# A change to a kernel

A Trainium2 kernel in raw Bass. Each change is traced through the code before it is run; then its result is given, and at the end why.

## The inputs

From the reference program:

~~~python
D_MODEL = 4096
BATCH = 1
SEQ = 256
DEPTH = 1
MEM_LEN = 256
HEAD_DIM = 128
DIL_GROUPS = ((128, 1), (512, 4), (2048, 16))
ATTN_WIDTH = 3 * D_MODEL // 8
CONV_WIDTH = 3 * D_MODEL // 8
XATTN_WIDTH = D_MODEL // 4
MIX_WIDTH = ATTN_WIDTH + CONV_WIDTH + XATTN_WIDTH
N_ATTN_HEADS = ATTN_WIDTH // HEAD_DIM
HEADS_PER_DIL = N_ATTN_HEADS // len(DIL_GROUPS)
N_XATTN_HEADS = 4
XATTN_HEAD_DIM = XATTN_WIDTH // N_XATTN_HEADS
CONV_K = 3
IN_COLS = 4 * ATTN_WIDTH + 4 * CONV_WIDTH + 2 * XATTN_WIDTH
BLOCK = 128
ROPE_THETA = 10000.0
EPS = 1e-6
NEG_INF = -1e30
kernel_name = "hybrid_dilated_conv_memory_layer"
_drawn_inputs = setup_inputs
def setup_inputs(seed: int = 0) -> dict:
    key = jax.random.key(seed)
    ks = jax.random.split(key, 10)
    f32 = jnp.float32
    x = jax.random.normal(ks[0], (BATCH, SEQ, D_MODEL), f32)
    mem = jax.random.normal(ks[1], (BATCH, MEM_LEN, D_MODEL), f32)
    pre_norm = 1.0 + 0.05 * jax.random.normal(ks[2], (DEPTH, D_MODEL), f32)
    w_in = jax.random.normal(ks[3], (DEPTH, D_MODEL, IN_COLS), f32) * D_MODEL ** -0.5
    conv_w = jax.random.normal(ks[4], (DEPTH, CONV_K, CONV_WIDTH), f32) * CONV_K ** -0.5
    mem_norm = 1.0 + 0.05 * jax.random.normal(ks[5], (DEPTH, D_MODEL), f32)
    w_mem_kv = jax.random.normal(ks[6], (DEPTH, D_MODEL, 2 * XATTN_WIDTH), f32) * D_MODEL ** -0.5
    w_out = jax.random.normal(ks[7], (DEPTH, MIX_WIDTH, D_MODEL), f32) * MIX_WIDTH ** -0.5
    post_norm = 1.0 + 0.05 * jax.random.normal(ks[8], (DEPTH, D_MODEL), f32)
    return {"x": x, "mem": mem, "pre_norm": pre_norm, "w_in": w_in, "conv_w": conv_w,
            "mem_norm": mem_norm, "w_mem_kv": w_mem_kv, "w_out": w_out,
            "post_norm": post_norm}
def setup_inputs(seed=0):
    import zlib
    import numpy as np
    out = dict(_drawn_inputs(seed))
    spreads = {}
    factors = {'mem_norm': 8.0}
    for name, (base, spread) in spreads.items():
        noise = np.random.default_rng([zlib.crc32(name.encode()), seed]).standard_normal(out[name].shape)
        drawn = base * np.exp(spread * noise) if base else spread * noise
        out[name] = __import__('jax').numpy.asarray(drawn.astype(out[name].dtype))
    for name, factor in factors.items():
        out[name] = (out[name] * factor).astype(out[name].dtype)
    return out
~~~

## The kernel

This version passes the check below. Parts that the changes do not touch are left out, as marked.

~~~python
import concourse.bass as bass
from concourse import mybir
from contextlib import ExitStack
F32 = mybir.dt.float32
F32R = mybir.dt.float32r
ALU = mybir.AluOpType
ACT = mybir.ActivationFunctionType
AX_X = mybir.AxisListType.X
P = 128
D = 4096
HALVES = 2
TOK = 256
KT = D // P
COLS = 512
RING = 4
CH = 16
MEM_CHUNKS = D // COLS
ATTN_W = CONV_W = 3 * D // 8
X_W = D // 4
HEAD = 128
XHEAD = 256
DILS = 3
HPG = COLS // HEAD
XPG = COLS // XHEAD
KEYS = P + TOK
TAPS = 3
EPS = 1e-6
SCALE = float(HEAD) ** -0.5
XSCALE = float(XHEAD) ** -0.5
LOWEST = -3.0e38
G_MEM, G_X, G_ATTN, G_CONV, G_OUT, G_END = 0, 4, 8, 20, 32, 40
COL_X = 4 * ATTN_W + 4 * CONV_W
OUT_ORDER = [(j + 12) % CH for j in range(CH)]
IN_ORDER = list(range(CH))
Y_CONV, Y_X = ATTN_W // P, (ATTN_W + CONV_W) // P
FIRST_ITEMS = [("mem", 0)]
for _m in range(1, MEM_CHUNKS):
    FIRST_ITEMS += [("mem", _m), ("w", 2 * _m - 2), ("w", 2 * _m - 1)]
FIRST_ITEMS += [("w", CH - 2), ("w", CH - 1)]
MEM_AT = [FIRST_ITEMS.index(("mem", _m)) for _m in range(MEM_CHUNKS)]
OUT_COLS = 1024
OUT_PIECES = D // OUT_COLS
PE_CUT = 8
EW_CUT = 12
V_PRE, V_MEM, V_CONV = 0, KT, 2 * KT
N_VEC = 2 * KT + TAPS * CONV_W // P
def hybrid_layer(nc, x, mem, pre_norm, w_in, conv_w, mem_norm, w_mem_kv, w_out, post_norm,
                 ident_in, rope_local, rope_q, rope_mem, masks, out):
    x_t = x.rearrange("a (h p) d -> p (a h) d", p=P)
    mem_t = mem.rearrange("a (h p) d -> p (a h) d", p=P)
    out_t = out.rearrange("a (h p) d -> p (a h) d", p=P)
    w_in_t = w_in.rearrange("a (c t p) n -> p (a c) t n", t=2, p=P)
    w_mem_t = w_mem_kv.rearrange("a (c t p) n -> p (a c) t n", t=2, p=P)
    w_out_t = w_out.rearrange("a (c t p) n -> p (a c) t n", t=2, p=P)
    with ExitStack() as ctx:
        KB = 1024
        base = -(-nc.sbuf_base // 64) * 64
        def at(name, kb, shape, dt=F32):
            return nc.alloc_sbuf_tensor_at(name, shape, dt, offset=base + int(kb * KB))
        x_hi = at("x_hi", 0, [P, KT, TOK], F32R)
        x_lo = at("x_lo", 32, [P, KT, TOK], F32R)
        y_norm = at("y_norm", 0, [P, HALVES, D])
        x_res = at("x_res", 32, [P, HALVES, D])
        y_hi = at("y_hi", 64, [P, KT, TOK], F32R)
        y_lo = at("y_lo", 96, [P, KT, TOK], F32R)
# ... lines 66 to 77 left out
        sig = at("sig", 116, [P, HALVES, COLS])
        raw = at("raw", 128, [P, RING, 2, COLS])
        w_hi = at("w_hi", 144, [P, RING, 2, COLS], F32R)
        w_lo = at("w_lo", 160, [P, RING, 2, COLS], F32R)
        mk_t = at("mk_t", 176, [P, 2 * 4, TOK])
        mv_s = at("mv_s", 184, [P, HALVES, 2, COLS])
        att = at("att", 176, [P, DILS, HALVES, COLS])
        conv_p = at("conv_p", 188, [P, HALVES, COLS])
        x_raw = at("x_raw", 192, [P, HALVES, COLS])
        conv_y = at("conv_y", 192, [P, 4, TOK])
        rot = at("rot", 196, [P, HALVES, COLS])
        b_s = at("b_s", 196, [P, HALVES, COLS])
        rot2 = at("rot2", 200, [P, COLS])
        g_post = at("g_post", 176, [P, D])
        ident = at("ident", 202, [P, P])
        vecs = at("vecs", 202.5, [P, N_VEC])
        cs_mem = at("cs_mem", 203, [P, 2, HALVES, XHEAD // 2])
        vec_rows = at("vec_rows", 205, [N_VEC, P])
        st = at("st", 207, [P, 192])
        squares = at("squares", 205, [P, HALVES, COLS], mybir.dt.bfloat16)
        mem_sq, x_sq, y_sq = (st[:, o:o + 16].rearrange("p (h c) -> p h c", h=2) for o in (0, 16, 32))
        row_sum, row_ms, row_rms = st[:, 48:50], st[:, 50:52], st[:, 52:54]
        mem_rstd, x_rstd, x_nrstd, y_rstd = (st[:, o:o + 2] for o in (54, 56, 58, 60))
# ... lines 101 to 104 left out
        acc = ctx.enter_context(nc.psum_tensor("acc", [P, 2, HALVES, COLS], F32))
        work = ctx.enter_context(nc.psum_tensor("work", [P, 4, COLS], F32))
        def sem(name):
            return ctx.enter_context(nc.semaphore(name))
        raw_landed = [sem(f"raw_landed{s}") for s in range(RING)]
        slot_seen = sem("slot_seen")
        hi_ready, lo_ready, chunks_used = sem("hi_ready"), sem("lo_ready"), sem("chunks_used")
        acc_free = [sem("acc_free0"), sem("acc_free1")]
        const_landed, mem_tab_landed, tab_landed = sem("const_landed"), sem("mem_tab_landed"), sem("tab_landed")
        mask_landed, post_landed = sem("mask_landed"), sem("post_landed")
        vecs_turned, vecs_ready = sem("vecs_turned"), sem("vecs_ready")
        x_landed, x_turned, x_hi_ready, x_lo_ready = (
            sem("x_landed"), sem("x_turned"), sem("x_hi_ready"), sem("x_lo_ready"))
        rms_step, rstd_ready = sem("rms_step"), sem("rstd_ready")
        rot_step, rot_ready, turned, turned_copied = (
            sem("rot_step"), sem("rot_ready"), sem("turned"), sem("turned_copied"))
        max_ready, sum_kept = sem("max_ready"), sem("sum_kept")
        scored, masked, neg_ready, exp_ready = sem("scored"), sem("masked"), sem("neg_ready"), sem("exp_ready")
        inv_ready = sem("inv_ready")
        probs_turned, probs_copied, mixed = sem("probs_turned"), sem("probs_copied"), sem("mixed")
        z_exp, gate_step, gated = sem("z_exp"), sem("gate_step"), sem("gated")
        fin_turned, fin_hi, fin_lo = sem("fin_turned"), sem("fin_hi"), sem("fin_lo")
        fac_min = sem("fac_min")
        fac_step, fac_exp, fac_ready, att_scaled = (
            sem("fac_step"), sem("fac_exp"), sem("fac_ready"), sem("att_scaled"))
        p_turned, tap2_ready, tap1_ready, conv_ready, y_mul = (
            sem("p_turned"), sem("tap2_ready"), sem("tap1_ready"), sem("conv_ready"), sem("y_mul"))
        tile_done = sem("tile_done")
        sq_ready, y_ready, out_ready, out_landed = (
            sem("sq_ready"), sem("y_ready"), sem("out_ready"), sem("out_landed"))
        def chunk_no(n, j):
            return n * CH + (MEM_CHUNKS + j)
        def group_done(n):
            return n * CH + (MEM_CHUNKS + CH)
        def halves_out(n, par, halves):
            return n + (2 - par + halves)
        block = ctx.enter_context(nc.Block())
        @block.sync
        def _(sp):
            for c, (kind, m) in enumerate(FIRST_ITEMS):
                if c >= RING:
                    sp.wait_ge(lo_ready, c - (RING - 1))
                source = mem_t[:, :, m * COLS:(m + 1) * COLS] if kind == "mem" else w_mem_t[:, m, :, 0:COLS]
                sp.dma_start(raw[:, c % RING], source).then_inc(raw_landed[c % RING], 16)
            def load_group(n, weights, col, order):
                for j in range(CH):
                    s = j % RING
                    sp.wait_ge(lo_ready, chunk_no(n, j) - (RING - 1))
                    sp.sem_inc(slot_seen, 1)
                    sp.dma_start(raw[:, s], weights[:, order[j], :, bass.ds(col, COLS)]
                                 ).then_inc(raw_landed[s], 16)
            for n, col in ((1, X_W), (2, COLS), (3, X_W + COLS)):
                load_group(n, w_mem_t, col, IN_ORDER)
            with sp.Fori(0, 2) as i:
                load_group(i * 2 + G_X, w_in_t, i * COLS + COL_X, IN_ORDER)
                load_group(i * 2 + (G_X + 1), w_in_t, i * COLS + (COL_X + X_W), IN_ORDER)
            with sp.Fori(0, DILS) as i:
                for part in range(4):
                    load_group(i * 4 + (G_ATTN + part), w_in_t, i * COLS + part * ATTN_W, IN_ORDER)
            with sp.Fori(0, 3) as i:
                for step, part in enumerate((0, 2, 1, 3)):
                    load_group(i * 4 + (G_CONV + step), w_in_t,
                               i * COLS + (4 * ATTN_W + part * CONV_W), IN_ORDER)
            with sp.Fori(0, 8) as i:
                load_group(i + G_OUT, w_out_t, i * COLS, OUT_ORDER)
            pieces = 0
            for h in range(HALVES):
                for q in range(OUT_PIECES):
                    pieces += 1
                    sp.wait_ge(out_ready, pieces)
                    sp.dma_start(out_t[:, h, q * OUT_COLS:(q + 1) * OUT_COLS],
                                 y_norm[:, h, q * OUT_COLS:(q + 1) * OUT_COLS]).then_inc(out_landed, 16)
            sp.wait_ge(out_landed, 16 * pieces)
        @block.gpsimd
        def _(pool_q):
            pool_q.dma_start(cs_mem[:], rope_mem).then_inc(mem_tab_landed, 16)
            for m in range(MEM_CHUNKS):
                if m > 0:
                    pool_q.wait_ge(x_lo_ready, m)
                pool_q.dma_start(x_raw[:], x_t[:, :, m * COLS:(m + 1) * COLS]).then_inc(x_landed, 16)
            pool_q.wait_ge(chunks_used, group_done(G_X - 1))
            pool_q.dma_start(cs_q[:], rope_q).then_inc(tab_landed, 16)
            pool_q.dma_start(cs_local[:], rope_local).then_inc(tab_landed, 16)
            pool_q.dma_start(mask[:], masks[0]).then_inc(mask_landed, 16)
            for g in range(1, DILS):
                pool_q.wait_ge(masked, 4 * g)
                pool_q.dma_start(mask[:], masks[g]).then_inc(mask_landed, 16)
            pool_q.wait_ge(chunks_used, group_done(G_OUT - 1))
            pool_q.dma_start(x_res[:], x_t).then_inc(post_landed, 16)
            pool_q.wait_ge(fin_lo, 16)
            pool_q.dma_start(g_post[:], post_norm.partition_broadcast(P)).then_inc(post_landed, 16)
        @block.tensor
        def _(pe):
            def turn_piece(src, banks, done):
                for t in range(4):
                    for h in range(HALVES):
                        last = nc.tensor.transpose(
                            work[:, banks[t // 2], (t % 2) * TOK + h * P:(t % 2) * TOK + (h + 1) * P],
                            src[:, h, t * P:(t + 1) * P], ident[:])
                last.then_inc(done, 1)
            def chunks(n, par, first, last, hi, lo, order=IN_ORDER):
                for j in range(first, last):
                    s = j % RING
                    if j == 0:
                        pe.wait_ge(acc_free[par], halves_out(n, par, 0))
                    if order is OUT_ORDER and j == CH - 2:
                        pe.wait_ge(fin_lo, 16)
                    product(chunk_no(n, j), s, j, order[j], par, hi, lo)
            def product(c, s, j, rows, par, hi, lo, halves=range(HALVES), used=True):
                pe.wait_ge(hi_ready, c + 1)
                pe.wait_ge(lo_ready, c + 1)
                for t in range(2):
                    k = 2 * rows + t
                    for h in halves:
                        into, tok = acc[:, par, h], slice(h * P, (h + 1) * P)
                        start, stop = j == 0 and t == 0, j == CH - 1 and t == 1
                        nc.tensor.matmul(into, hi[:, k, tok], w_hi[:, s, t], start=start, stop=False)
                        nc.tensor.matmul(into, hi[:, k, tok], w_lo[:, s, t], start=False, stop=False)
                        mm = nc.tensor.matmul(into, lo[:, k, tok], w_hi[:, s, t], start=False, stop=stop)
                if used:
                    mm.then_inc(chunks_used, 1)
                return mm
            def turn_x(m):
                pe.wait_ge(x_landed, m * 16 + 16)
                turn_piece(x_raw, (2, 3), x_turned)
            def turn_rotated(r, banks):
                pe.wait_ge(rot_ready, r * 4 + 4)
                turn_piece(rot, banks, turned)
            def turn_final(src, banks, ready, count):
                pe.wait_ge(ready, count)
                turn_piece(src, banks, fin_turned)
            pe.wait_ge(const_landed, 64)
            nc.tensor.transpose(work[:, 0, 0:N_VEC], vec_rows[:], ident[0:N_VEC, 0:N_VEC]).then_inc(vecs_turned, 1)
            pe.wait_ge(vecs_ready, 1)
            for c, (kind, m) in enumerate(FIRST_ITEMS):
                if kind == "mem":
                    pe.wait_ge(raw_landed[c % RING], 16 * (c // RING + 1))
                    if m >= 2:
                        pe.wait_ge(lo_ready, MEM_AT[m - 2] + 1)
                    turn_piece(raw[:, c % RING], (0, 1) if m % 2 == 0 else (2, 3), chunks_used)
                else:
                    product(c, c % RING, m, m, 0, y_hi, y_lo)
            chunks(1, 1, 0, 1, y_hi, y_lo)
            turn_x(0)
            chunks(1, 1, 1, 4, y_hi, y_lo)
            turn_rotated(0, (0, 1))
            chunks(1, 1, 4, 7, y_hi, y_lo)
            turn_x(1)
            chunks(1, 1, 7, 11, y_hi, y_lo)
            turn_x(2)
            chunks(1, 1, 11, CH, y_hi, y_lo)
            chunks(2, 0, 0, 1, y_hi, y_lo)
            turn_x(3)
            chunks(2, 0, 1, 6, y_hi, y_lo)
            turn_x(4)
            chunks(2, 0, 6, 11, y_hi, y_lo)
            turn_x(5)
            chunks(2, 0, 11, CH, y_hi, y_lo)
            chunks(3, 1, 0, 1, y_hi, y_lo)
            turn_x(6)
            chunks(3, 1, 1, 4, y_hi, y_lo)
            turn_rotated(1, (0, 1))
            chunks(3, 1, 4, 9, y_hi, y_lo)
            turn_x(7)
            chunks(3, 1, 9, CH, y_hi, y_lo)
            pe.wait_ge(x_lo_ready, MEM_CHUNKS)
            chunks(G_X, 0, 0, PE_CUT, x_hi, x_lo)
            with pe.Fori(0, 2) as i:
                chunks(i * 2 + G_X, 0, PE_CUT, CH, x_hi, x_lo)
                n = i * 2 + (G_X + 1)
                chunks(n, 1, 0, 4, x_hi, x_lo)
                turn_rotated(i + 2, (0, 1))
                chunks(n, 1, 4, 6, x_hi, x_lo)
                pe.wait_ge(turned_copied, i * 2 + 6)
                for hd in range(XPG):
                    for q in range(HALVES):
                        for d in range(2):
                            mm = nc.tensor.matmul(
                                work[:, 2 + hd, q * TOK:(q + 1) * TOK],
                                q_t[:, 2 * hd + d, q * P:(q + 1) * P],
                                mk_t[:, bass.ds(i * 4 + (2 * hd + d), 1), :].rearrange("p a b -> p (a b)"),
# ... lines 286 to 288 left out
                for hd in range(XPG):
                    pe.wait_ge(exp_ready, i * 4 + (2 * hd + 2))
                    for kk in range(HALVES):
                        for q in range(HALVES):
# ... lines 293 to 296 left out
                chunks(n, 1, 8, 10, x_hi, x_lo)
                pe.wait_ge(probs_copied, i * 2 + 2)
                pe.wait_ge(acc_free[1], halves_out(G_X - 1, 1, 2))
                for q in range(HALVES):
                    for hd in range(XPG):
# ... lines 302 to 314 left out
            with pe.Fori(0, DILS) as i:
# ... lines 316 to 322 left out
                chunks(n + 2, 0, 4, 6, x_hi, x_lo)
                pe.wait_ge(turned_copied, i * 4 + 12)
                for hd in range(HPG):
                    nc.tensor.matmul(work[:, hd, 0:P], q_t[:, hd, 0:P], k_t[:, hd, 0:P],
# ... lines 327 to 330 left out
                for hd in range(HPG):
                    pe.wait_ge(exp_ready, i * 8 + (2 * hd + 10))
                    nc.tensor.transpose(work[:, hd, 0:P], probs[:, hd, 0:P], ident[:])
                    for kk in range(2):
# ... lines 335 to 338 left out
                chunks(n + 3, 1, 0, 5, x_hi, x_lo)
                pe.wait_ge(probs_copied, i * 4 + 8)
                pe.wait_ge(acc_free[0], halves_out(n + 2, 0, 2))
                for hd in range(HPG):
                    nc.tensor.matmul(work[:, 0, hd * HEAD:(hd + 1) * HEAD], probs_t[:, hd, 0:P],
# ... lines 344 to 355 left out
            def convolution(i, hi, lo, order):
                n = i * 4 + G_CONV
                chunks(n, 0, PE_CUT, CH, x_hi, x_lo)
                chunks(n + 1, 1, 0, 6, x_hi, x_lo)
                pe.wait_ge(att_scaled, i * 2 + 2)
                turn_piece(att_y, (0, 1), fin_turned)
                chunks(n + 1, 1, 6, CH, x_hi, x_lo)
                chunks(n + 2, 0, 0, 4, x_hi, x_lo)
                pe.wait_ge(acc_free[1], halves_out(n + 1, 1, 2))
                turn_piece(conv_p, (0, 1), p_turned)
                chunks(n + 2, 0, 4, CH, x_hi, x_lo)
# ... lines 367 to 372 left out
            convolution(2, y_hi, y_lo, OUT_ORDER)
            with pe.Fori(0, 3) as i:
                n = i * 2 + G_OUT
                chunks(n, 0, PE_CUT, CH, y_hi, y_lo, OUT_ORDER)
                chunks(n + 1, 1, 0, CH, y_hi, y_lo, OUT_ORDER)
                chunks(n + 2, 0, 0, PE_CUT, y_hi, y_lo, OUT_ORDER)
            chunks(G_END - 2, 0, PE_CUT, CH, y_hi, y_lo, OUT_ORDER)
            last = G_END - 1
            chunks(last, 1, 0, CH - RING, y_hi, y_lo, OUT_ORDER)
            for h in range(HALVES):
                for j in range(CH - RING, CH):
                    mm = product(chunk_no(last, j), j % RING, j, OUT_ORDER[j], 1, y_hi, y_lo, halves=[h], used=False)
                mm.then_inc(tile_done, 1)
        @block.scalar
        def _(act):
            def hi(n, first, last):
                for j in range(first, last):
                    s = j % RING
                    act.wait_ge(raw_landed[s], n * (16 * CH // RING) + 16 * ((MEM_CHUNKS + j) // RING + 1))
                    act.wait_ge(chunks_used, chunk_no(n, j) - (RING - 1))
                    nc.scalar.activation(w_hi[:, s], raw[:, s], ACT.Copy).then_inc(hi_ready, 1)
            def square_piece(m, src, sq):
                for h in range(HALVES):
                    nc.scalar.activation(squares[:, h], src[:, h], ACT.Square, accum_out=sq[:, h, m:m + 1])
            def split_piece(dst_hi, banks, gain, tile, done):
                for t in range(4):
                    last = nc.scalar.activation(
                        dst_hi[:, bass.ds(tile + t, 1), :].rearrange("p a b -> p (a b)"),
                        work[:, banks[t // 2], (t % 2) * TOK:(t % 2 + 1) * TOK], ACT.Copy,
                        scale=vecs[:, bass.ds(tile + (gain + t), 1)])
                last.then_inc(done, 1)
            def split_x(m):
                act.wait_ge(x_turned, m + 1)
                square_piece(m, x_raw, x_sq)
                split_piece(x_hi, (2, 3), V_PRE, m * 4, x_hi_ready)
            def copy_turned(r, banks, dst):
                act.wait_ge(turned, r + 1)
                for b in range(2):
                    nc.scalar.activation(dst[:, 2 * b:2 * b + 2], work[:, banks[b]].rearrange("p (a b) -> p a b", a=2),
                                         ACT.Copy).then_inc(turned_copied, 1)
            def evacuate(n, par, dst, rstd):
                act.wait_ge(chunks_used, group_done(n))
                for h in range(HALVES):
                    nc.scalar.activation(dst[h], acc[:, par, h], ACT.Copy, scale=rstd[:, h:h + 1]
                                         ).then_inc(acc_free[par], 1)
            def z_exps(n, par):
                act.wait_ge(chunks_used, group_done(n))
                for h in range(HALVES):
                    nc.scalar.activation(sig[:, h], acc[:, par, h], ACT.Exp, scale=x_nrstd[:, h:h + 1]
                                         ).then_inc(z_exp, 1)
            def final_hi(f, kt, banks):
                act.wait_ge(fin_turned, f + 1)
                for b in range(2):
                    nc.scalar.activation(y_hi[:, bass.ds(kt + 2 * b, 2), :],
                                         work[:, banks[b]].rearrange("p (a b) -> p a b", a=2),
                                         ACT.Copy).then_inc(fin_hi, 1)
            act.dma_start(ident[:], ident_in).then_inc(const_landed, 16)
            for first, rows in ((V_MEM, mem_norm.rearrange("a (k p) -> (a k) p", p=P)),
                                (V_PRE, pre_norm.rearrange("a (k p) -> (a k) p", p=P)),
                                (V_CONV, conv_w.rearrange("a t (k p) -> (a t k) p", p=P))):
                act.dma_start(vec_rows[first:first + rows.shape[0], :], rows).then_inc(const_landed, 16)
            for par in range(2):
                act.sem_inc(acc_free[par], 2)
            act.wait_ge(vecs_ready, 1)
            for c, (kind, m) in enumerate(FIRST_ITEMS):
                act.wait_ge(raw_landed[c % RING], 16 * (c // RING + 1))
                if kind == "mem":
                    if m > 0:
                        act.wait_ge(hi_ready, MEM_AT[m - 1] + 1)
                    square_piece(m, raw[:, c % RING], mem_sq)
                    act.wait_ge(chunks_used, c + 1)
                    split_piece(y_hi, (0, 1) if m % 2 == 0 else (2, 3), V_MEM, 4 * m, hi_ready)
                else:
                    if c >= RING:
                        act.wait_ge(chunks_used, c - (RING - 1))
                    nc.scalar.activation(w_hi[:, c % RING], raw[:, c % RING], ACT.Copy).then_inc(hi_ready, 1)
            hi(1, 0, 1)
            act.wait_ge(rms_step, 2)
            nc.scalar.activation(row_rms, row_ms, ACT.Sqrt).then_inc(rms_step, 1)
            hi(1, 1, 6)
            split_x(0)
            hi(1, 6, 8)
# ... lines 455 to 484 left out
            with act.Fori(0, 2) as i:
# ... lines 486 to 498 left out
                for hd in range(XPG):
                    act.wait_ge(probs_turned, i * 2 + (hd + 1))
                    nc.scalar.activation(xprobs_t[:, hd], work[:, hd].rearrange("p (a b) -> p a b", a=2),
                                         ACT.Copy).then_inc(probs_copied, 1)
                hi(n + 1, 12, CH)
                hi(n + 2, 0, 4)
# ... lines 505 to 540 left out
            with act.Fori(0, 3) as i:
# ... lines 542 to 561 left out
                for b in range(2):
                    act.wait_ge(y_mul, i * 2 + (b + 1))
                    nc.scalar.activation(y_hi[:, bass.ds(i * 4 + (Y_CONV + 2 * b), 2), :],
                                         conv_y[:, 2 * b:2 * b + 2], ACT.Copy).then_inc(fin_hi, 1)
                hi(n + 4, 10, EW_CUT)
            def square_rows(n, par, g):
                act.wait_ge(chunks_used, group_done(n))
                for h in range(HALVES):
                    nc.scalar.activation(squares[:, h], acc[:, par, h], ACT.Square,
                                         accum_out=y_sq[:, h, bass.ds(g, 1)]).then_inc(sq_ready, 1)
# ... lines 572 to 592 left out
        def _(dve):
            V = nc.vector
            def lo(n, first, last):
                for j in range(first, last):
                    s = j % RING
                    dve.wait_ge(hi_ready, chunk_no(n, j) + 1)
                    V.tensor_tensor(w_lo[:, s], raw[:, s], w_hi[:, s].bitcast(F32), ALU.subtract
                                    ).then_inc(lo_ready, 1)
            def split_piece(dst_hi, dst_lo, banks, gain, tile, done):
                for t in range(4):
                    last = V.scalar_tensor_tensor(
                        dst_lo[:, bass.ds(tile + t, 1), :].rearrange("p a b -> p (a b)"),
                        work[:, banks[t // 2], (t % 2) * TOK:(t % 2 + 1) * TOK],
                        vecs[:, bass.ds(tile + (gain + t), 1)],
                        dst_hi[:, bass.ds(tile + t, 1), :].rearrange("p a b -> p (a b)").bitcast(F32),
                        ALU.mult, ALU.subtract)
                last.then_inc(done, 1)
            def split_x(m):
                dve.wait_ge(x_hi_ready, m + 1)
                split_piece(x_hi, x_lo, (2, 3), V_PRE, m * 4, x_lo_ready)
            def mean_square(sq, step, halves=slice(0, HALVES)):
                V.tensor_reduce(row_sum[:, halves], sq[:, halves], AX_X, ALU.add).then_inc(rms_step, 1)
                dve.wait_ge(rms_step, step + 1)
                V.tensor_scalar(row_ms[:, halves], row_sum[:, halves], 1.0 / D, EPS, ALU.mult, ALU.add
                                ).then_inc(rms_step, 1)
            def rstd_of(rstd, step, halves=slice(0, HALVES)):
                dve.wait_ge(rms_step, step + 3)
                V.reciprocal(rstd[:, halves], row_rms[:, halves]).then_inc(rstd_ready, 1)
            def rotate(n, par, h, rr, cs, heads, half):
                rstd = (mem_rstd if cs is cs_mem else x_rstd)[:, h:h + 1]
                a = acc[:, par, h].rearrange("p (g s d) -> p g s d", g=heads, s=2)
                o = rot[:, h].rearrange("p (g s d) -> p g s d", g=heads, s=2)
                r2 = rot2[:, :].rearrange("p (s g d) -> p s g d", s=2, g=heads)
                cos = cs[:, 0, h].unsqueeze(1).to_broadcast([P, 2 * heads, half])
                sin = cs[:, 1, h].unsqueeze(1).to_broadcast([P, heads, half])
                dve.wait_ge(chunks_used, group_done(n))
                V.scalar_tensor_tensor(rot[:, h].rearrange("p (g d) -> p g d", d=half),
                                       acc[:, par, h].rearrange("p (g d) -> p g d", d=half),
# ... lines 631 to 636 left out
                dve.wait_ge(rot_step, rr * 2 + 2)
                V.tensor_tensor(o[:, :, 0], o[:, :, 0], r2[:, 0], ALU.subtract).then_inc(rot_ready, 1)
                dve.wait_ge(acc_free[par], halves_out(n, par, h + 1))
                V.tensor_tensor(o[:, :, 1], o[:, :, 1], r2[:, 1], ALU.add).then_inc(rot_ready, 1)
            def gate_front(zi):
                for h in range(HALVES):
                    dve.wait_ge(z_exp, zi * 2 + (h + 1))
                    V.tensor_scalar(sig[:, h], sig[:, h], 1.0, None, ALU.add).then_inc(gate_step, 1)
                for h in range(HALVES):
                    dve.wait_ge(gate_step, zi * 4 + (h + 1))
                    V.reciprocal(sig[:, h], sig[:, h]).then_inc(gate_step, 1)
            def gate_back(zi, n, par):
                for h in range(HALVES):
                    dve.wait_ge(gate_step, zi * 4 + (h + 3))
                    V.scalar_tensor_tensor(sig[:, h], acc[:, par, h], x_rstd[:, h:h + 1], sig[:, h],
                                           ALU.mult, ALU.mult).then_inc(acc_free[par], 1)
            def final_lo(f, kt, banks):
                for b in range(2):
                    dve.wait_ge(fin_hi, f * 2 + (b + 1))
                    V.tensor_tensor(y_lo[:, bass.ds(kt + 2 * b, 2), :],
                                    work[:, banks[b]].rearrange("p (a b) -> p a b", a=2),
                                    y_hi[:, bass.ds(kt + 2 * b, 2), :].bitcast(F32), ALU.subtract
                                    ).then_inc(fin_lo, 1)
            dve.wait_ge(vecs_turned, 1)
            V.tensor_copy(vecs[:], work[:, 0, 0:N_VEC]).then_inc(vecs_ready, 1)
            dve.wait_ge(vecs_ready, 1)
            for c, (kind, m) in enumerate(FIRST_ITEMS):
                dve.wait_ge(hi_ready, c + 1)
                if kind == "mem":
                    split_piece(y_hi, y_lo, (0, 1) if m % 2 == 0 else (2, 3), V_MEM, 4 * m, lo_ready)
                else:
                    V.tensor_tensor(w_lo[:, c % RING], raw[:, c % RING], w_hi[:, c % RING].bitcast(F32),
                                    ALU.subtract).then_inc(lo_ready, 1)
            mean_square(mem_sq, 0)
            lo(1, 0, 3)
            rstd_of(mem_rstd, 0)
            lo(1, 3, 4)
            dve.wait_ge(mem_tab_landed, 16)
            dve.wait_ge(rstd_ready, 1)
# ... lines 676 to 747 left out
            with dve.Fori(0, DILS) as i:
# ... lines 749 to 761 left out
                for hd in range(HPG):
                    dve.wait_ge(scored, i * 4 + (hd + 5))
                    V.tensor_tensor(probs[:, hd], work[:, hd, 0:KEYS], mask[:], ALU.add).then_inc(masked, 1)
                    if hd == 1:
                        lo(n + 2, 10, 11)
# ... lines 767 to 810 left out
            def tap(i, t, k, ready):
                shift = TAPS - 1 - k
                V.scalar_tensor_tensor(conv_y[:, t, shift:TOK],
                                       work[:, t // 2, (t % 2) * TOK:(t % 2 + 1) * TOK - shift],
                                       vecs[:, bass.ds(i * 4 + (V_CONV + k * (CONV_W // P) + t), 1)],
                                       conv_y[:, t, shift:TOK], ALU.mult, ALU.add).then_inc(ready, 1)
            with dve.Fori(0, 3) as i:
# ... lines 818 to 828 left out
                lo(n + 2, 0, 4)
                dve.wait_ge(chunks_used, group_done(n + 1))
                dve.wait_ge(acc_free[0], halves_out(n, 0, 2))
                for h in range(HALVES):
# ... lines 833 to 856 left out
                for b in range(2):
                    V.tensor_tensor(conv_y[:, 2 * b:2 * b + 2], conv_y[:, 2 * b:2 * b + 2],
                                    work[:, 2 + b].rearrange("p (a b) -> p a b", a=2), ALU.mult).then_inc(y_mul, 1)
                lo(n + 4, 9, 10)
                for b in range(2):
# ... lines 862 to 866 left out
            def gain_rows(n, par, g):
                for h in range(HALVES):
                    dve.wait_ge(sq_ready, g * 2 + (h + 1))
                    V.tensor_tensor(y_norm[:, h, bass.ds(g * COLS, COLS)], acc[:, par, h],
                                    g_post[:, bass.ds(g * COLS, COLS)], ALU.mult).then_inc(acc_free[par], 1)
# ... lines 872 to 897 left out
_INS = ['x', 'mem', 'pre_norm', 'w_in', 'conv_w', 'mem_norm', 'w_mem_kv', 'w_out', 'post_norm']
def _rope_table(first, dim):
    import numpy as np
    half = dim // 2
    inv = (np.float32(1.0) / (np.float32(10000.0) ** (np.arange(half, dtype=np.float32) / np.float32(half))))
    ang = (np.arange(first, first + TOK, dtype=np.float32)[:, None] * inv[None, :].astype(np.float32))
    both = np.stack([np.cos(ang), np.sin(ang)]).astype(np.float32)
    return np.ascontiguousarray(both.reshape(2, HALVES, P, half).transpose(2, 0, 1, 3))
def _mask_table():
    import numpy as np
    out = np.empty((DILS, P, KEYS), np.float32)
    for g, (window, dil) in enumerate(((128, 1), (512, 4), (2048, 16))):
        dist = np.arange(TOK)[:, None] - np.arange(TOK)[None, :]
        seen = (dist >= 0) & (dist <= window) & (dist % dil == 0)
        full = np.where(seen, np.float32(0), np.float32(-1e30))
        out[g, :, :P] = full[:P, :P]
        out[g, :, P:] = full[P:]
    return out
def kernel(**inputs):
# ... lines 917 to 928 left out
    for name, a in [(n, inputs[n]) for n in _INS] + list(consts.items()):
        a = _np.ascontiguousarray(a)
        arrays[f"in_{name}_dram"] = a
        args.append(nc.dram_tensor(f"in_{name}_dram", a.shape, mybir.dt.from_np(a.dtype), kind="ExternalInput").ap())
    args.append(nc.dram_tensor("out_0_dram", (1, TOK, D), F32, kind="ExternalOutput").ap())
# ... lines 934 to 937 left out
~~~

## The check

Each version is built for the chip and then run in the instruction-level simulator with its race detector on. The run must end, and the outputs must be finite and agree with the reference within bounds. A version can fail by a data race, a semaphore race, a deadlock, NaN or inf, wrong values, a read of memory that it has not written, or a refusal by the build. The simulator fills memory that was never written with NaN and refuses most reads of bytes that still belong to an earlier tile.

## Change 1, to the kernel above

~~~diff
--- before.py
+++ after.py
@@ -14,7 +14,7 @@
 COLS = 512
 RING = 4
 CH = 16
-MEM_CHUNKS = D // COLS
+PIECES = D // COLS
 ATTN_W = CONV_W = 3 * D // 8
 X_W = D // 4
 HEAD = 128
@@ -33,11 +33,6 @@
 OUT_ORDER = [(j + 12) % CH for j in range(CH)]
 IN_ORDER = list(range(CH))
 Y_CONV, Y_X = ATTN_W // P, (ATTN_W + CONV_W) // P
-FIRST_ITEMS = [("mem", 0)]
-for _m in range(1, MEM_CHUNKS):
-    FIRST_ITEMS += [("mem", _m), ("w", 2 * _m - 2), ("w", 2 * _m - 1)]
-FIRST_ITEMS += [("w", CH - 2), ("w", CH - 1)]
-MEM_AT = [FIRST_ITEMS.index(("mem", _m)) for _m in range(MEM_CHUNKS)]
 OUT_COLS = 1024
 OUT_PIECES = D // OUT_COLS
 PE_CUT = 8
@@ -83,7 +78,7 @@
         mv_s = at("mv_s", 184, [P, HALVES, 2, COLS])
         att = at("att", 176, [P, DILS, HALVES, COLS])
         conv_p = at("conv_p", 188, [P, HALVES, COLS])
-        x_raw = at("x_raw", 192, [P, HALVES, COLS])
+        piece = at("piece", 188, [P, 2, HALVES, COLS])
         conv_y = at("conv_y", 192, [P, 4, TOK])
         rot = at("rot", 196, [P, HALVES, COLS])
         b_s = at("b_s", 196, [P, HALVES, COLS])
@@ -110,11 +105,13 @@
         slot_seen = sem("slot_seen")
         hi_ready, lo_ready, chunks_used = sem("hi_ready"), sem("lo_ready"), sem("chunks_used")
         acc_free = [sem("acc_free0"), sem("acc_free1")]
+        vecs_landed = sem("vecs_landed")
         const_landed, mem_tab_landed, tab_landed = sem("const_landed"), sem("mem_tab_landed"), sem("tab_landed")
         mask_landed, post_landed = sem("mask_landed"), sem("post_landed")
         vecs_turned, vecs_ready = sem("vecs_turned"), sem("vecs_ready")
-        x_landed, x_turned, x_hi_ready, x_lo_ready = (
-            sem("x_landed"), sem("x_turned"), sem("x_hi_ready"), sem("x_lo_ready"))
+        first_landed = [sem("first_landed0"), sem("first_landed1")]
+        piece_landed = [sem("piece_landed0"), sem("piece_landed1")]
+        piece_turned, piece_hi, piece_lo = sem("piece_turned"), sem("piece_hi"), sem("piece_lo")
         rms_step, rstd_ready = sem("rms_step"), sem("rstd_ready")
         rot_step, rot_ready, turned, turned_copied = (
             sem("rot_step"), sem("rot_ready"), sem("turned"), sem("turned_copied"))
@@ -133,19 +130,30 @@
         sq_ready, y_ready, out_ready, out_landed = (
             sem("sq_ready"), sem("y_ready"), sem("out_ready"), sem("out_landed"))
         def chunk_no(n, j):
-            return n * CH + (MEM_CHUNKS + j)
+            return n * CH + j
         def group_done(n):
-            return n * CH + (MEM_CHUNKS + CH)
+            return n * CH + CH
+        def piece_wait(eng, m):
+            if m < 2:
+                eng.wait_ge(first_landed[m], 16)
+            else:
+                eng.wait_ge(piece_landed[m % 2], 16 * (m // 2))
+        def piece_source(m):
+            source = mem_t if m < PIECES else x_t
+            return source[:, :, m % PIECES * COLS:(m % PIECES + 1) * COLS]
         def halves_out(n, par, halves):
             return n + (2 - par + halves)
         block = ctx.enter_context(nc.Block())
         @block.sync
         def _(sp):
-            for c, (kind, m) in enumerate(FIRST_ITEMS):
-                if c >= RING:
-                    sp.wait_ge(lo_ready, c - (RING - 1))
-                source = mem_t[:, :, m * COLS:(m + 1) * COLS] if kind == "mem" else w_mem_t[:, m, :, 0:COLS]
-                sp.dma_start(raw[:, c % RING], source).then_inc(raw_landed[c % RING], 16)
+            sp.dma_start(ident[:], ident_in).then_inc(const_landed, 16)
+            for m in range(2):
+                sp.dma_start(piece[:, m], piece_source(m)).then_inc(first_landed[m], 16)
+                sp.dma_start(raw[:, m], w_mem_t[:, m, :, 0:COLS]).then_inc(raw_landed[m], 16)
+            for j in range(2, CH):
+                if j >= RING:
+                    sp.wait_ge(lo_ready, j - (RING - 1))
+                sp.dma_start(raw[:, j % RING], w_mem_t[:, j, :, 0:COLS]).then_inc(raw_landed[j % RING], 16)
             def load_group(n, weights, col, order):
                 for j in range(CH):
                     s = j % RING
@@ -178,10 +186,9 @@
         @block.gpsimd
         def _(pool_q):
             pool_q.dma_start(cs_mem[:], rope_mem).then_inc(mem_tab_landed, 16)
-            for m in range(MEM_CHUNKS):
-                if m > 0:
-                    pool_q.wait_ge(x_lo_ready, m)
-                pool_q.dma_start(x_raw[:], x_t[:, :, m * COLS:(m + 1) * COLS]).then_inc(x_landed, 16)
+            for m in range(2, 2 * PIECES):
+                pool_q.wait_ge(piece_lo, m - 1)
+                pool_q.dma_start(piece[:, m % 2], piece_source(m)).then_inc(piece_landed[m % 2], 16)
             pool_q.wait_ge(chunks_used, group_done(G_X - 1))
             pool_q.dma_start(cs_q[:], rope_q).then_inc(tab_landed, 16)
             pool_q.dma_start(cs_local[:], rope_local).then_inc(tab_landed, 16)
@@ -209,6 +216,8 @@
                         pe.wait_ge(acc_free[par], halves_out(n, par, 0))
                     if order is OUT_ORDER and j == CH - 2:
                         pe.wait_ge(fin_lo, 16)
+                    if n is G_MEM and j % 2 == 0:
+                        pe.wait_ge(piece_lo, j // 2 + 1)
                     product(chunk_no(n, j), s, j, order[j], par, hi, lo)
             def product(c, s, j, rows, par, hi, lo, halves=range(HALVES), used=True):
                 pe.wait_ge(hi_ready, c + 1)
@@ -224,26 +233,30 @@
                 if used:
                     mm.then_inc(chunks_used, 1)
                 return mm
+            def turn_mem(m):
+                piece_wait(pe, m)
+                if 2 <= m < PIECES:
+                    pe.wait_ge(piece_lo, m - 1)
+                elif m > PIECES:
+                    pe.wait_ge(piece_lo, m)
+                turn_piece(piece[:, m % 2], (0, 1) if m < PIECES and m % 2 == 0 else (2, 3), piece_turned)
             def turn_x(m):
-                pe.wait_ge(x_landed, m * 16 + 16)
-                turn_piece(x_raw, (2, 3), x_turned)
+                turn_mem(PIECES + m)
             def turn_rotated(r, banks):
                 pe.wait_ge(rot_ready, r * 4 + 4)
                 turn_piece(rot, banks, turned)
             def turn_final(src, banks, ready, count):
                 pe.wait_ge(ready, count)
                 turn_piece(src, banks, fin_turned)
-            pe.wait_ge(const_landed, 64)
-            nc.tensor.transpose(work[:, 0, 0:N_VEC], vec_rows[:], ident[0:N_VEC, 0:N_VEC]).then_inc(vecs_turned, 1)
+            pe.wait_ge(const_landed, 16)
+            turn_mem(0)
+            pe.wait_ge(vecs_landed, 48)
+            nc.tensor.transpose(work[:, 2, 0:N_VEC], vec_rows[:], ident[0:N_VEC, 0:N_VEC]).then_inc(vecs_turned, 1)
             pe.wait_ge(vecs_ready, 1)
-            for c, (kind, m) in enumerate(FIRST_ITEMS):
-                if kind == "mem":
-                    pe.wait_ge(raw_landed[c % RING], 16 * (c // RING + 1))
-                    if m >= 2:
-                        pe.wait_ge(lo_ready, MEM_AT[m - 2] + 1)
-                    turn_piece(raw[:, c % RING], (0, 1) if m % 2 == 0 else (2, 3), chunks_used)
-                else:
-                    product(c, c % RING, m, m, 0, y_hi, y_lo)
+            for m in range(1, PIECES):
+                turn_mem(m)
+                chunks(0, 0, 2 * m - 2, 2 * m, y_hi, y_lo)
+            chunks(0, 0, CH - 2, CH, y_hi, y_lo)
             chunks(1, 1, 0, 1, y_hi, y_lo)
             turn_x(0)
             chunks(1, 1, 1, 4, y_hi, y_lo)
@@ -267,7 +280,7 @@
             chunks(3, 1, 4, 9, y_hi, y_lo)
             turn_x(7)
             chunks(3, 1, 9, CH, y_hi, y_lo)
-            pe.wait_ge(x_lo_ready, MEM_CHUNKS)
+            pe.wait_ge(piece_lo, 2 * PIECES)
             chunks(G_X, 0, 0, PE_CUT, x_hi, x_lo)
             with pe.Fori(0, 2) as i:
                 chunks(i * 2 + G_X, 0, PE_CUT, CH, x_hi, x_lo)
@@ -388,8 +401,9 @@
             def hi(n, first, last):
                 for j in range(first, last):
                     s = j % RING
-                    act.wait_ge(raw_landed[s], n * (16 * CH // RING) + 16 * ((MEM_CHUNKS + j) // RING + 1))
-                    act.wait_ge(chunks_used, chunk_no(n, j) - (RING - 1))
+                    act.wait_ge(raw_landed[s], n * (16 * CH // RING) + 16 * (j // RING + 1))
+                    if n is not G_MEM or j >= RING:
+                        act.wait_ge(chunks_used, chunk_no(n, j) - (RING - 1))
                     nc.scalar.activation(w_hi[:, s], raw[:, s], ACT.Copy).then_inc(hi_ready, 1)
             def square_piece(m, src, sq):
                 for h in range(HALVES):
@@ -401,10 +415,18 @@
                         work[:, banks[t // 2], (t % 2) * TOK:(t % 2 + 1) * TOK], ACT.Copy,
                         scale=vecs[:, bass.ds(tile + (gain + t), 1)])
                 last.then_inc(done, 1)
+            def split_mem(m):
+                piece_wait(act, m)
+                if m > 0:
+                    act.wait_ge(piece_hi, m)
+                square_piece(m % PIECES, piece[:, m % 2], mem_sq if m < PIECES else x_sq)
+                act.wait_ge(piece_turned, m + 1)
+                if m < PIECES:
+                    split_piece(y_hi, (0, 1) if m % 2 == 0 else (2, 3), V_MEM, 4 * m, piece_hi)
+                else:
+                    split_piece(x_hi, (2, 3), V_PRE, 4 * (m - PIECES), piece_hi)
             def split_x(m):
-                act.wait_ge(x_turned, m + 1)
-                square_piece(m, x_raw, x_sq)
-                split_piece(x_hi, (2, 3), V_PRE, m * 4, x_hi_ready)
+                split_mem(PIECES + m)
             def copy_turned(r, banks, dst):
                 act.wait_ge(turned, r + 1)
                 for b in range(2):
@@ -426,26 +448,19 @@
                     nc.scalar.activation(y_hi[:, bass.ds(kt + 2 * b, 2), :],
                                          work[:, banks[b]].rearrange("p (a b) -> p a b", a=2),
                                          ACT.Copy).then_inc(fin_hi, 1)
-            act.dma_start(ident[:], ident_in).then_inc(const_landed, 16)
             for first, rows in ((V_MEM, mem_norm.rearrange("a (k p) -> (a k) p", p=P)),
                                 (V_PRE, pre_norm.rearrange("a (k p) -> (a k) p", p=P)),
                                 (V_CONV, conv_w.rearrange("a t (k p) -> (a t k) p", p=P))):
-                act.dma_start(vec_rows[first:first + rows.shape[0], :], rows).then_inc(const_landed, 16)
+                act.dma_start(vec_rows[first:first + rows.shape[0], :], rows).then_inc(vecs_landed, 16)
             for par in range(2):
                 act.sem_inc(acc_free[par], 2)
             act.wait_ge(vecs_ready, 1)
-            for c, (kind, m) in enumerate(FIRST_ITEMS):
-                act.wait_ge(raw_landed[c % RING], 16 * (c // RING + 1))
-                if kind == "mem":
-                    if m > 0:
-                        act.wait_ge(hi_ready, MEM_AT[m - 1] + 1)
-                    square_piece(m, raw[:, c % RING], mem_sq)
-                    act.wait_ge(chunks_used, c + 1)
-                    split_piece(y_hi, (0, 1) if m % 2 == 0 else (2, 3), V_MEM, 4 * m, hi_ready)
-                else:
-                    if c >= RING:
-                        act.wait_ge(chunks_used, c - (RING - 1))
-                    nc.scalar.activation(w_hi[:, c % RING], raw[:, c % RING], ACT.Copy).then_inc(hi_ready, 1)
+            split_mem(0)
+            hi(G_MEM, 0, 2)
+            for m in range(1, PIECES):
+                hi(G_MEM, 2 * m, 2 * m + 1)
+                split_mem(m)
+                hi(G_MEM, 2 * m + 1, 2 * m + 2)
             hi(1, 0, 1)
             act.wait_ge(rms_step, 2)
             nc.scalar.activation(row_rms, row_ms, ACT.Sqrt).then_inc(rms_step, 1)
@@ -607,9 +622,14 @@
                         dst_hi[:, bass.ds(tile + t, 1), :].rearrange("p a b -> p (a b)").bitcast(F32),
                         ALU.mult, ALU.subtract)
                 last.then_inc(done, 1)
+            def split_mem(m):
+                dve.wait_ge(piece_hi, m + 1)
+                if m < PIECES:
+                    split_piece(y_hi, y_lo, (0, 1) if m % 2 == 0 else (2, 3), V_MEM, 4 * m, piece_lo)
+                else:
+                    split_piece(x_hi, x_lo, (2, 3), V_PRE, 4 * (m - PIECES), piece_lo)
             def split_x(m):
-                dve.wait_ge(x_hi_ready, m + 1)
-                split_piece(x_hi, x_lo, (2, 3), V_PRE, m * 4, x_lo_ready)
+                split_mem(PIECES + m)
             def mean_square(sq, step, halves=slice(0, HALVES)):
                 V.tensor_reduce(row_sum[:, halves], sq[:, halves], AX_X, ALU.add).then_inc(rms_step, 1)
                 dve.wait_ge(rms_step, step + 1)
@@ -658,15 +678,14 @@
                                     y_hi[:, bass.ds(kt + 2 * b, 2), :].bitcast(F32), ALU.subtract
                                     ).then_inc(fin_lo, 1)
             dve.wait_ge(vecs_turned, 1)
-            V.tensor_copy(vecs[:], work[:, 0, 0:N_VEC]).then_inc(vecs_ready, 1)
+            V.tensor_copy(vecs[:], work[:, 2, 0:N_VEC]).then_inc(vecs_ready, 1)
             dve.wait_ge(vecs_ready, 1)
-            for c, (kind, m) in enumerate(FIRST_ITEMS):
-                dve.wait_ge(hi_ready, c + 1)
-                if kind == "mem":
-                    split_piece(y_hi, y_lo, (0, 1) if m % 2 == 0 else (2, 3), V_MEM, 4 * m, lo_ready)
-                else:
-                    V.tensor_tensor(w_lo[:, c % RING], raw[:, c % RING], w_hi[:, c % RING].bitcast(F32),
-                                    ALU.subtract).then_inc(lo_ready, 1)
+            split_mem(0)
+            lo(G_MEM, 0, 2)
+            for m in range(1, PIECES):
+                lo(G_MEM, 2 * m, 2 * m + 1)
+                split_mem(m)
+                lo(G_MEM, 2 * m + 1, 2 * m + 2)
             mean_square(mem_sq, 0)
             lo(1, 0, 3)
             rstd_of(mem_rstd, 0)
~~~

### Trace

1. The diff in order.
- `MEM_CHUNKS` becomes `PIECES` (8). `FIRST_ITEMS` and `MEM_AT` go.
- `x_raw` (192, 4 KiB) becomes `piece` at 188, `[P, 2, HALVES, COLS]`.
- New semaphores: `vecs_landed`, `first_landed`, `piece_landed`, `piece_turned`, `piece_hi`, `piece_lo`. The x semaphores go.
- `chunk_no` and `group_done` lose the offset 8. `piece_wait` and `piece_source` are new.
- SP loads ident, pieces 0 and 1, and the group 0 weights. The gpsimd queue loads pieces 2 to 15.
- PE: `turn_mem`, `turn_x` through it, the vector transpose into bank 2, and group 0 through `chunks`.
- ACT and DVE: `split_mem`, with group 0 through `hi` and `lo`. DVE copies `vecs` from bank 2.

2. Ring counts. Group 0 puts 4 loads on each slot. `hi` waits for `n * 64 + 16 * (j // RING + 1)`: j=0 gives 16, j=15 gives 64, group 1 j=0 gives 80. The SP load for j=4 waits `lo_ready` 1, j=15 waits 12, and group 1 j=0 waits 13. Each value means that the former chunk of that slot has been read by ACT (`hi_ready` precedes `lo_ready`) and by DVE. Overwriting `w_hi` for j=4 waits `chunks_used` 1, and j=15 waits 12. The removed offset 8 matches the eight mem items that no longer increment these counters.

3. Piece counts. m=2 waits `piece_landed[0]` 16, m=3 waits `piece_landed[1]` 16, m=4 waits 32, m=15 waits 112 on slot 1. Slot 1 receives m=3,5,...,15, seven loads, 112. The refill of m waits `piece_lo` m-1, so piece m-2 has passed DVE; `piece_hi` precedes that, and ACT had waited for `piece_turned`. PE transposes and ACT squares of the old slot are finished. Two loads never count together on one semaphore, which the Trainium skill's DMA page warns about.

4. Could the start lock up? PE waits `const_landed` 16, turns piece 0 into banks 0 and 1, then waits `vecs_landed` 48 (three loads) and transposes into bank 2. DVE waits `vecs_turned`, copies, and raises `vecs_ready`. ACT then splits piece 0 and makes chunks 0 and 1; DVE follows. PE turns piece 1 and waits `piece_lo` 1 for chunk 0. Middle trip m=4: ACT `hi` j=8 waits `chunks_used` 5, and PE gives chunk 4 after turning piece 3, needing `piece_lo` 3. Last trip m=7: j=14 waits 11, and PE gives chunk 10 after turning piece 6. No cycle appears.

5. Does group 0 read unfinished `y_hi` or `y_lo`? Chunk j reads tiles 2j and 2j+1, from piece j//2. At even j, `pe.wait_ge(piece_lo, j // 2 + 1)` covers it; j=14 waits 8. `n is G_MEM` compares plain 0 with 0 in group 0. The j=0 wait `halves_out(0, 0, 0)` is 2, met by ACT's `sem_inc`.

6. PSUM banks. DVE reads bank 2 for `vecs`, and PE waits `vecs_ready` before piece 1 enters banks 2 and 3. For m=2 to 7, `piece_lo` m-1 frees the bank pair of m-2. For m=8 no such wait is written, but chunk 14 has already waited `piece_lo` 8, so piece 7's banks are free. For m above 8, `piece_lo` m is waited. `turn_rotated(0, (0, 1))` comes after piece 6 was consumed.

7. `squares` (205 to 207) overlaps `vec_rows`. ACT first writes `squares` after `vecs_ready`, hence after the transpose read the rows. `piece_hi` m separates later rewrites. DVE reaches `mean_square(mem_sq, 0)` after `piece_hi` 8, behind all mem squares on ACT's FIFO queue. The load of `ident`, now on SP, is waited by PE.

8. SBUF extent of `piece`: 2*2*512*4 = 8192 bytes, so 188 to 196 KiB. Slot 0 is 188 to 192 and slot 1 is 192 to 196. `rot` begins at 196. `att` (176 to 188), `conv_p` and `g_post` belong to later phases. `mv_s = at("mv_s", 184, [P, HALVES, 2, COLS])` is also 8192 bytes, 184 to 192, so its upper 4 KiB is slot 0. The old `x_raw` at 192 missed it.

9. When is `mv_s` written? Groups 1 and 3 take columns `X_W` and `X_W + COLS`, the value halves. The store calls lie in left-out lines, so the index order must be taken from the declared shape. The other buffers put `HALVES` where the token half is indexed (`acc[:, par, h]`, `sig[:, h]`). With `[P, HALVES, 2, COLS]`, token half h comes first and the value group second. Group 1 then writes `mv_s[:, 0, 0]` at 184 to 186 and `mv_s[:, 1, 0]` at 188 to 190. Group 3 writes 186 to 188 and 190 to 192.

10. Is slot 0 idle by then? PE turns piece 10 (`turn_x(2)`) at j=11 of group 1. Once DVE raises `piece_lo` to 11, the gpsimd queue issues piece 12 into slot 0. That piece is turned by `turn_x(4)` in group 2 after j=6, and piece 14 by `turn_x(6)` in group 3. Group 1's evacuation waits only `chunks_used` 32 in `evacuate`, then its activation writes 188 to 190. No wait there names `piece_landed[0]`. The write therefore meets piece 12's DMA write or its later PE and ACT reads. Piece 14's load, waiting `piece_lo` 13, later rewrites the stored values, which the x groups read.

11. Does another order escape? With the value group indexed first, group 1 would fill 184 to 188 and group 3 would fill 188 to 192. `turn_x(7)` precedes the last chunks of group 3, so slot 0 would be dead by then. That order conflicts with the declared dimensions but is not excluded by a printed line.

12. Weighing. The counters, the banks and the start order close by the waits quoted. The open fault is the overlap of `piece[:, 0]` with `mv_s[:, 1, 0]`: under the declared layout it arises on every schedule, first as unordered accesses to the same SBUF bytes and only afterwards as wrong values. The forecast is a data race, with real doubt because the index order is in unseen lines.

Verdict before the run: it fails with a data race (chance of passing: 40 in 100).

### Result

The version failed with a data race.

~~~text
RaceCondition: Single-core race (core 0)
WRITE(mv_s_72) without proper synchronization with prior op WRITE(piece_75) that updates piece_landed0 to 96, but this WRITE only waited on piece_landed0 >= 80. The prior op is SDMA packets on SWDGE queue 0 (qPoolDynamic) engines 0,1,2,3,4,5,6,7,8,9,10,11,12,13,14,15 (#11 on engine 0).
Prior Instruction I-1950 :  PL DMACopy wait:S[piece_lo]>=11 out=[dt.float32@piece_75_set:[[2048, 128], [512, 2], [1, 512]]] in=[dt.float32@in_x_dram_set+2048:[[4096, 128], [524288, 2], [1, 512]]] queue=qPoolDynamic mode=Copy oob_is_err=True cce_op=AluOpType.bypass single_packet=False ant_dge_precooked=False  update:S[piece_landed0]+=16
Current Instruction I-8084 : ACT Activation out=[dt.float32@mv_s_72_set+1024:[[2048, 128], [1, 512]]] in=[dt.float32@acc_set+1536:[[2048, 128], [1, 512]], 0, dt.float32@st_85_set+55:[[192, 128], [1, 1]], 0] func=ActivationFunctionType.Copy  update:S[acc_free1]++1
~~~

## Trying a fix

Steps 8 to 10 found it: `mv_s_72_set+1024` is `mv_s[:, 1, 0]`, byte 188 KiB, the start of `piece` slot 0. The load reaching 96 is piece 12; the write covers 80. Slot 0 needs bytes idle through piece 14: `x_lo`'s last four tiles, at 60 KiB.

~~~diff
--- before.py
+++ after.py
@@ -79,5 +79,5 @@
         att = at("att", 176, [P, DILS, HALVES, COLS])
         conv_p = at("conv_p", 188, [P, HALVES, COLS])
-        piece = at("piece", 188, [P, 2, HALVES, COLS])
+        piece = [at("piece0", 60, [P, HALVES, COLS]), at("piece1", 192, [P, HALVES, COLS])]
         conv_y = at("conv_y", 192, [P, 4, TOK])
         rot = at("rot", 196, [P, HALVES, COLS])
@@ -149,5 +149,5 @@
             sp.dma_start(ident[:], ident_in).then_inc(const_landed, 16)
             for m in range(2):
-                sp.dma_start(piece[:, m], piece_source(m)).then_inc(first_landed[m], 16)
+                sp.dma_start(piece[m][:], piece_source(m)).then_inc(first_landed[m], 16)
                 sp.dma_start(raw[:, m], w_mem_t[:, m, :, 0:COLS]).then_inc(raw_landed[m], 16)
             for j in range(2, CH):
@@ -189,5 +189,5 @@
             for m in range(2, 2 * PIECES):
                 pool_q.wait_ge(piece_lo, m - 1)
-                pool_q.dma_start(piece[:, m % 2], piece_source(m)).then_inc(piece_landed[m % 2], 16)
+                pool_q.dma_start(piece[m % 2][:], piece_source(m)).then_inc(piece_landed[m % 2], 16)
             pool_q.wait_ge(chunks_used, group_done(G_X - 1))
             pool_q.dma_start(cs_q[:], rope_q).then_inc(tab_landed, 16)
@@ -240,5 +240,5 @@
                 elif m > PIECES:
                     pe.wait_ge(piece_lo, m)
-                turn_piece(piece[:, m % 2], (0, 1) if m < PIECES and m % 2 == 0 else (2, 3), piece_turned)
+                turn_piece(piece[m % 2], (0, 1) if m < PIECES and m % 2 == 0 else (2, 3), piece_turned)
             def turn_x(m):
                 turn_mem(PIECES + m)
@@ -420,5 +420,5 @@
                 if m > 0:
                     act.wait_ge(piece_hi, m)
-                square_piece(m % PIECES, piece[:, m % 2], mem_sq if m < PIECES else x_sq)
+                square_piece(m % PIECES, piece[m % 2], mem_sq if m < PIECES else x_sq)
                 act.wait_ge(piece_turned, m + 1)
                 if m < PIECES:
~~~

Slot 0 fills 60 to 64 KiB and slot 1 fills 192 to 196, so neither meets `mv_s` or `rot`. Only the split of piece 15 writes `x_lo` tiles 28 to 31, and DVE first waits `piece_hi` 16, after ACT and PE finished piece 14. The new risks are an alias in the left-out allocations and a later fault that the race hid. Both look small, because the `x_lo` bytes must stay intact once split. Chance of passing: 88 in 100.

The patched version passed the check.

The pass confirms that moving slot 0 off `mv_s` removes the race and that the check finds no other fault behind it, though not how a chip behaves, since the patched version was not run on one. The patch cures the fault: it adds no wait, and both slots keep their double buffering. Two separate allocations replace one block.

## Why change 1 failed

Waits that guard the uses of one buffer do not order the uses of another buffer on the same bytes, unless some chain of waits joins the two. Here the store of group 1 to `mv_s[:, 1, 0]` is ordered after the landing of piece 10 (count 80), but no chain orders it after the landing of piece 12 (count 96). `mv_s` ends at 192 KiB and the old `x_raw` began there, so before the change the addresses alone kept loads and value stores apart. The race detector asks that a write be ordered after the prior write.

A chip would be harmed, by the code. Group 3 needs `acc_free[1]` at 4, so group 1 is stored before piece 14 is turned. Piece 14 shares those bytes, so either it or the stored values are spoiled (not run).

The trace in hindsight. The forecast of the change was right, and steps 8 to 10 decided it.

Step 10 is false in one detail: "`turn_x(4)` in group 2 after j=6". `chunks(2, 0, 1, 6)` ends at j=5, so the turn follows j=5 and precedes j=6. The finding does not depend on it.

Step 9 took the index order from the declared shape because the store calls are left out. The `+1024` beside `acc_set+1536` settles it and closes the doubt of step 11. The pass of the patched version agrees with steps 2 to 7, which found no other fault.

To carry over. When a buffer placed at a fixed address grows or moves downward, compare its new byte range with every other placement. For each overlap, check that waits, directly or through a chain over other engines, order each write of one buffer against every read and write of the other on the shared bytes, and that no value still needed is overwritten.
